# A change to a kernel

A Trainium2 kernel in Tile. Each change is traced through the code before it is run; then its result is given, and at the end why.

## The inputs

From the reference program:

~~~python
D_MODEL = 1024
BATCH = 1
SEQ = 512
DEPTH = 1
DEC_BATCH = 1
DEC_SEQ = 1024
PAST_LEN = 128
D_MIX = D_MODEL
D_ATTN = D_MIX // 2
D_POOL = D_MIX - D_ATTN
HEAD_DIM = 64
N_HEADS = D_ATTN // HEAD_DIM
N_KV_HEADS = 2
GROUP = N_HEADS // N_KV_HEADS
D_Q = N_HEADS * HEAD_DIM
D_KV = N_KV_HEADS * HEAD_DIM
POOL_WINDOWS = (2, 4, 8, 16)
N_POOL_GROUPS = len(POOL_WINDOWS)
POOL_GROUP_DIM = D_POOL // N_POOL_GROUPS
D_IN = D_Q + 2 * D_KV + D_POOL
D_FF = 4 * D_MODEL
GRID_W = 64
ROPE_THETA = 10000.0
Q_BLOCK = 128
EPS = 1e-6
N_MOD = 6
kernel_name = "hymba_attn_pool_encoder"
_first_inputs = setup_inputs
_drawn_inputs = setup_inputs
def setup_inputs(seed: int = 0) -> dict:
    key = jax.random.key(seed)
    ks = jax.random.split(key, 20)
    f32 = jnp.float32
    def nrm(k, shape, scale):
        return jax.random.normal(k, shape, f32) * scale
    def gain(k, shape):
        return 1.0 + 0.02 * jax.random.normal(k, shape, f32)
    return {
        "x_prompt": nrm(ks[0], (BATCH, SEQ, D_MODEL), 1.0),
        "x_sample": nrm(ks[1], (DEC_BATCH, DEC_SEQ, D_MODEL), 1.0),
        "c_prompt": nrm(ks[2], (BATCH, D_MODEL), 1.0),
        "c_sample": nrm(ks[3], (DEC_BATCH, D_MODEL), 1.0),
        "w_ada": nrm(ks[4], (DEPTH, D_MODEL, N_MOD * D_MODEL), 0.5 * D_MODEL ** -0.5),
        "b_ada": nrm(ks[5], (DEPTH, N_MOD * D_MODEL), 0.01),
        "g_pre_mix": gain(ks[6], (DEPTH, D_MODEL)),
        "g_post_mix": gain(ks[7], (DEPTH, D_MODEL)),
        "g_pre_mlp": gain(ks[8], (DEPTH, D_MODEL)),
        "g_post_mlp": gain(ks[9], (DEPTH, D_MODEL)),
        "w_in": nrm(ks[10], (DEPTH, D_MODEL, D_IN), D_MODEL ** -0.5),
        "g_q": gain(ks[11], (DEPTH, HEAD_DIM)),
        "g_k": gain(ks[12], (DEPTH, HEAD_DIM)),
        "w_pool": nrm(ks[13], (DEPTH, N_POOL_GROUPS, POOL_GROUP_DIM, POOL_GROUP_DIM), POOL_GROUP_DIM ** -0.5),
        "pool_scale": gain(ks[14], (DEPTH, D_POOL)),
        "w_out": nrm(ks[15], (DEPTH, D_MIX, D_MODEL), D_MIX ** -0.5),
        "w_ff1": nrm(ks[16], (DEPTH, D_MODEL, D_FF), D_MODEL ** -0.5),
        "w_ff2": nrm(ks[17], (DEPTH, D_FF, D_MODEL), D_FF ** -0.5),
    }
def setup_inputs(seed=0):
    import zlib
    import numpy as np
    out = dict(_first_inputs(seed))
    spreads = {}
    factors = {'b_ada': 3.901,
     'g_pre_mix': 8.0,
     'g_post_mix': 23.143,
     'g_pre_mlp': 98.729,
     'g_post_mlp': 105.773,
     'g_q': 118.64,
     'g_k': 121.396,
     'pool_scale': 68.161}
    for name, (base, spread) in spreads.items():
        noise = np.random.default_rng([zlib.crc32(name.encode()), seed]).standard_normal(out[name].shape)
        drawn = base * np.exp(spread * noise) if base else spread * noise
        out[name] = __import__('jax').numpy.asarray(drawn.astype(out[name].dtype))
    for name, factor in factors.items():
        out[name] = (out[name] * factor).astype(out[name].dtype)
    return out
def setup_inputs(seed=0):
    import zlib
    import numpy as np
    out = dict(_drawn_inputs(seed))
    spreads = {}
    factors = {'g_pre_mlp': 2.675, 'g_post_mlp': 2.771, 'g_q': 8.0, 'g_k': 8.0}
    for name, (base, spread) in spreads.items():
        noise = np.random.default_rng([zlib.crc32(name.encode()), seed]).standard_normal(out[name].shape)
        drawn = base * np.exp(spread * noise) if base else spread * noise
        out[name] = __import__('jax').numpy.asarray(drawn.astype(out[name].dtype))
    for name, factor in factors.items():
        out[name] = (out[name] * factor).astype(out[name].dtype)
    return out
~~~

## The kernel

This version passes the check below. Parts that the changes do not touch are left out, as marked.

~~~python
from contextlib import ExitStack
import concourse.bass as bass
import concourse.tile as tile
from concourse import mybir
from concourse._compat import with_exitstack
F32 = mybir.dt.float32
F32R = mybir.dt.float32r
I32 = mybir.dt.int32
BF16 = mybir.dt.bfloat16
AF = mybir.ActivationFunctionType
AL = mybir.AluOpType
AX = mybir.AxisListType
PSUM = bass.MemoryType.PSUM
KB = 8
NFB = 32
# ... lines 16 to 19 left out
def weave(fg, bgs):
    credit = [0.0] * len(bgs)
    for _ in fg:
        for i, (bg, rate) in enumerate(bgs):
            credit[i] += rate
            while credit[i] >= 1.0:
                credit[i] -= 1.0
                next(bg, None)
def drain(g):
    for _ in g:
        pass
def chain(*gs):
    for g in gs:
        yield from g
@with_exitstack
def hymba_encoder_layer(ctx, tc, xp, xs, ns_, vec, gqk, rope, edge, ident_in, w_ada_c,
                        w_in_k, w_in, w_pool, w_out, w_ff1, w_ff2, yp, ys):
    nc = tc.nc
    T = {0: 512, 1: 1024}
    NH = {0: 1, 1: 2}
    X = {0: xp, 1: xs}
    Y = {0: yp, 1: ys}
    def open_pool(name, bufs=1, **kw):
        g = tc.tile_pool(name=name, bufs=bufs, reuse_waits="tile", **kw)
        p = g.__enter__()
        return p, (lambda: g.__exit__(None, None, None))
    def open_each(prefix, n, **kw):
        ps = [open_pool(f"{prefix}{i}", **kw) for i in range(n)]
        def close():
            for _, c in reversed(ps):
                c()
        return [p for p, _ in ps], close
    const = ctx.enter_context(tc.tile_pool(name="const", bufs=1))
    rpool = ctx.enter_context(tc.tile_pool(name="rpool", bufs=2))
# ... lines 54 to 67 stand in the diff
    vt = const.tile([128, NV], F32, name="vt")
    dma(vt, vec)
    ident = const.tile([128, 128], F32, name="ident")
    dma(ident, ident_in)
    ones = const.tile([128, 128], F32, name="ones")
    nc.vector.memset(ones, 1.0)
    mod = const.tile([128, 48, 2], F32, name="mod")
    a_mix = const.tile([128, KB, 2], F32, name="a_mix")
    a_mlp = const.tile([128, KB, 2], F32, name="a_mlp")
    gg_mix = const.tile([128, KB, 2], F32, name="gg_mix")
    gg_mlp = const.tile([128, KB, 2], F32, name="gg_mlp")
    edge_t = const.tile([128, 4, 2, 8], F32, name="edge_t")
    wp = const.tile([128, 4, 128], F32, name="wp")
    def bvec(off, n):
        return vt[:, off:off + n].unsqueeze(2).to_broadcast([128, n, 2])
    sc = const.tile([128, 2, KB], F32, name="sc")
    cvt = vt[:, V_C:V_C + 16].rearrange("p (c k) -> p c k", c=2)
    nc.scalar.activation(out=sc, in_=cvt, func=AF.Exp, scale=-1.0)
    nc.vector.tensor_scalar(sc, sc, 1.0, None, op0=AL.add)
    nc.vector.reciprocal(sc, sc)
    nc.vector.tensor_tensor(sc, sc, cvt, AL.mult)
    def load_raw(src, n=1024):
        r = rpool.tile([128, 1024], F32, tag="raw", name="raw")
        dma(r[:, :n], src)
        return r
    wp_ = [None]
    def load_w(src, n=1024, dst=None):
        r = load_raw(src, n)
        if dst is None:
            fh, fl = (wp_[0].tile([128, 1024], F32R, tag=t, name=t)[:, :n] for t in ("wh", "wl"))
        else:
            fh, fl = dst()
        nc.scalar.activation(out=fh, in_=r[:, :n], func=AF.Copy)
        nc.vector.tensor_tensor(fl, r[:, :n], fh.bitcast(F32), AL.subtract)
        return tuple(f.rearrange("p (k m) -> p k m", m=128) for f in (fh, fl))
    w_seq = []
    w_ready = []
    AHEAD = 2
    def next_w():
        while w_seq and len(w_ready) < AHEAD + 1:
            w_ready.append(load_w(*w_seq.pop(0)))
        return w_ready.pop(0)
    def mm_tile():
        return ps_mm.tile([128, 512], F32, tag="mm", name="mm")
    def block(ps, wh, wl, acts, ks=range(KB)):
        for i, k in enumerate(ks):
            ah, al = acts[k]
            nc.tensor.matmul(ps, lhsT=wh[:, k, :], rhs=ah, start=(i == 0), stop=False)
            nc.tensor.matmul(ps, lhsT=wh[:, k, :], rhs=al, start=False, stop=False)
            nc.tensor.matmul(ps, lhsT=wl[:, k, :], rhs=ah, start=False, stop=(i == len(ks) - 1))
            if i % 2 or i == len(ks) - 1:
                yield
    def rsqrt_small(out, ms, shape, pool, tag):
        t = pool.tile(shape, F32, tag=tag + "t", name="rs_t")
        nc.vector.tensor_scalar(out.bitcast(I32), ms.bitcast(I32), -0.5, MAGIC, op0=AL.mult, op1=AL.add)
        for _ in range(3):
            nc.vector.tensor_tensor(t, out, out, AL.mult)
            nc.vector.scalar_tensor_tensor(t, t, -0.5, ms, op0=AL.mult, op1=AL.mult)
            nc.vector.scalar_tensor_tensor(out, t, 1.5, out, op0=AL.add, op1=AL.mult)
    def norm_bc(ms, n=4):
        rs = st_p.tile([128, n], F32, tag="nv_rs", name="nv_rs")
        rsqrt_small(rs, ms, [128, n], st_p, "nv")
# ... lines 130 to 133 left out
        rt = st_p.tile([128, n * 128], F32, tag="nv_R", name="nv_R")
        nc.scalar.activation(out=rt, in_=r, func=AF.Copy)
        return rt
    def square_sums(m, sq, first, last):
        n = m.shape[1]
        for j in range(n):
            nc.tensor.matmul(m[:, j, :], lhsT=sq[:, j * 128:(j + 1) * 128], rhs=ones,
                             start=first and j == 0, stop=last and j == n - 1)
    def sums_tile(n=4):
        return ps_m.tile([128, n, 128], F32, tag="m", name="nv_m")
    def norm_sums(m):
        n = m.shape[1]
        ms = st_p.tile([128, n], F32, tag="nv_ms", name="nv_ms")
        nc.vector.tensor_scalar(ms, m[:, :, 0], 1.0 / 1024.0, EPS, op0=AL.mult, op1=AL.add)
        return norm_bc(ms, n)
    def norm_vec(sqs):
        m = sums_tile(sqs[0].shape[1] // 128)
        for i, sq in enumerate(sqs):
            square_sums(m, sq, i == 0, i == len(sqs) - 1)
        return norm_sums(m)
    def sumsq_add(ss, src, m, eng):
        sq = ss if m == 0 else st_p.tile([128, 512], F32, tag="sq", name="sq")[:, :src.shape[-1]]
        nc.scalar.activation(out=sq, in_=src, func=AF.Square)
        if 0 < m < KB - 1:
            eng.tensor_tensor(ss, ss, sq, AL.add)
        return sq
    def modulate(xt, R, a, sh, hh, hl, pin=False, eng=None):
        (eng or nc.vector).tensor_tensor(xt, xt, R, AL.mult)
        ins = nc.scalar.activation(out=xt, in_=xt, func=AF.Identity, bias=sh, scale=a)
        if pin:
            tc.keep_in_program_order(ins)
        nc.scalar.activation(out=hh, in_=xt, func=AF.Copy)
        nc.vector.tensor_tensor(hl, xt, hh.bitcast(F32), AL.subtract)
    def gemv_part(c, jb, r, cb, out):
        return nc.vector.tensor_tensor_reduce(out=out, in0=r, in1=cb, op0=AL.mult, op1=AL.add,
                                              scale=1.0, scalar=0.0, accum_out=mod[:, jb, c:c + 1])
    def mod_mix(c, k):
        mc = mod[:, k:k + 9:8, c]
        nc.vector.tensor_tensor(mc, mc, vt[:, V_B + k:V_B + k + 9:8], AL.add)
        nc.vector.scalar_tensor_tensor(a_mix[:, k, c:c + 1], mod[:, 8 + k, c:c + 1], 1.0,
                                       vt[:, V_GPM + k:V_GPM + k + 1], op0=AL.add, op1=AL.mult)
    def gemv_done(c, j0):
        mc = mod[:, j0:j0 + 8, c]
        nc.vector.tensor_tensor(mc, mc, vt[:, V_B + j0:V_B + j0 + 8], AL.add)
# ... lines 178 to 184 left out
    def gemv_cols(c, cb, lo=16, hi=48, pool=None):
        late = []
# ... lines 187 to 204 left out
        for hf in range(2):
# ... lines 206 to 215 left out
    pq, pq_close = open_pool("pq", side="right")
    pd, pd_close = open_pool("pd", side="right")
    pc, pc_close = open_each("pc", 3, side="right")
    pa, pa_close = open_pool("pa")
# ... lines 220 to 259 left out
    def raw_tile():
        return rpool.tile([128, 1024], F32, tag="raw", name="raw")
    def make_h(c, hf, pool):
        R = R_t[c, hf]
# ... lines 264 to 273 left out
        for k in range(KB):
            if hf == 0:
                mod_mix(c, k)
            hh = pool[k].tile([128, 512], F32R, name=f"hh{hf}_{k}")
            hl = pool[k].tile([128, 512], F32R, name=f"hl{hf}_{k}")
# ... lines 279 to 281 left out
            modulate(x2[:, k % 2], R, a_mix[:, k, c:c + 1], mod[:, k, c:c + 1], hh, hl,
                     eng=nc.gpsimd if hf and k > 3 else nc.vector)
            h_t[c, hf, k] = (hh, hl)
            yield
    def evac(ps, t=None):
        t = st_p.tile([128, 512], F32, tag="ss", name="xT") if t is None else t
# ... lines 288 to 294 left out
    def qk_post(c, hf, xT, blk):
# ... lines 296 to 299 left out
        sq = st_p.tile([128, 512], F32, tag="sq", name="sqh")
# ... lines 301 to 313 left out
        t2 = tmp("t2", "t2")
# ... lines 315 to 321 left out
        hl = inp.tile([128, 2, 512], F32R, tag="rh", name="rh", bufs=2)
        nc.scalar.activation(out=hl[:, 0], in_=tt, func=AF.Copy)
        nc.vector.tensor_tensor(hl[:, 1], tt, hl[:, 0].bitcast(F32), AL.subtract)
        sl = slice(hf * 512, (hf + 1) * 512)
# ... lines 326 to 348 left out
    def u_load(g, f, u):
        lo, hi = (8, 528) if f == 0 else (0, 520)
# ... lines 351 to 384 left out
            po = st_p.tile([128, 512], F32, tag="sq", name="po")
# ... lines 386 to 389 left out
    def in_proj_p():
# ... lines 391 to 396 left out
        ss = st_p.tile([128, 512], F32, tag="ss", name="ss")
# ... lines 398 to 401 left out
        for k in range(KB):
            if k == 0:
                nc.scalar.activation(out=ss, in_=hp[k], func=AF.Square)
            else:
                sq = st_p.tile([128, 512], F32, tag="sq", name="sq")
                nc.scalar.activation(out=sq, in_=hp[k], func=AF.Square)
                nc.vector.tensor_tensor(ss, ss, sq, AL.add)
        R = norm_vec([ss])
        late = []
# ... lines 411 to 415 left out
        for k in range(KB):
            g = []
            for jb in (k, 8 + k):
# ... lines 419 to 421 left out
                ins = gemv_part(0, jb, r, cb0, junk)
# ... lines 423 to 451 left out
        for g in range(1, 4):
            w = pc[3 - g].tile([128, 8, 128], F32, name=f"pu{g}")
            dma(w, w_in[6 + g].rearrange("p k m -> p (k m)"))
            ps = mm_tile()
# ... lines 456 to 466 left out
    def in_proj_s():
        pend = []
        ws = {}
        for blk, hf in [(b, f) for f in range(2) for b in S_IN[:3]] + [(b, f) for b in S_IN[3:] for f in range(2)]:
            if hf == 0:
                ws[blk] = next_w()
            wh, wl = ws[blk]
            ps = mm_tile()
# ... lines 475 to 488 left out
    def attention(c, pool):
# ... lines 490 to 494 left out
        def qk(u, h):
# ... lines 496 to 524 left out
            else:
                nc.vector.tensor_scalar(pr, pr, den, None, op0=AL.mult)
            state[u][h] = pr
        def tr(u, h, f):
            pr = state[u][h]
            t = ps_t.tile([128, 4, 128], F32, tag="t", name="pT")
            for k in range(4):
                nc.tensor.transpose(t[:, k, :], pr[:, (4 * f + k) * 128:(4 * f + k + 1) * 128], ident)
            hi = state[u]["ph"][:, 4 * f:4 * f + 4, h, :]
            lo = state[u]["pl"][:, 4 * f:4 * f + 4, h, :]
            nc.scalar.activation(out=hi, in_=t, func=AF.Copy)
            nc.vector.tensor_tensor(lo, t, hi.bitcast(F32), AL.subtract)
        def pv(u):
            qb, j = units[u]
            kv = j // 2
            st = state.pop(u)
            x = ps_x.tile([128, 2, 128], F32, tag="x", name="x")
            for k in range(nkb):
# ... lines 543 to 545 left out
                if k % 4 == 3:
                    yield
            ao = pool.tile([128, 2, 128], F32, tag="ao", name="ao", bufs=2)
            nc.scalar.activation(out=ao, in_=x, func=AF.Copy)
            put(a_d[c][j].rearrange("h p d t -> (p d) h t")[:, :, qb * 128:(qb + 1) * 128], ao)
        nu = len(units)
        for i in range(2 * nu + 3):
            if i < 2 * nu:
                qk(i // 2, i % 2)
                yield
            if 1 <= i <= 2 * nu:
                for f in range(ns):
                    tr((i - 1) // 2, (i - 1) % 2, f)
                    yield
            if i >= 3 and i % 2 == 1:
                yield from pv((i - 3) // 2)
    ss_t = {}
    acc = {}
    hb = {}
    ring = [[], 0]
    land_ = [None, 0]
    def land():
        return land_[0].tile([128, 512], F32, tag="x", name="x", bufs=land_[1])
    def pair():
        pools, n = ring
        ring[1] += 1
        n %= sum(b for _, b in pools)
        for i, (pool, b) in enumerate(pools):
            if n < b:
                return tuple(pool.tile([128, 512], F32R, tag=f"f{t}{i}", name=f"f{t}", bufs=b) for t in "hl")
            n -= b
    def hi_lo(c, hf):
        return [(t[:, 0], t[:, 1]) for t in hb[c, hf]]
    def out_proj(c, hf):
        sl = slice(hf * 512, (hf + 1) * 512)
        acts = {}
        for k in (4, 5, 6, 7, 0, 1, 2, 3):
            if k < 4:
                if k < 2:
                    r, r2 = acc[c, hf][2 * k:2 * k + 2]
                else:
                    t = raw_tile()
                    r, r2 = t[:, 0:512], t[:, 512:1024]
                for p, z in enumerate((r, r2)):
                    for h in range(2):
                        dma(z[h * 64:h * 64 + 64], a_d[c][k, h, p, :, sl])
                nc.gpsimd.tensor_tensor(r, r, r2, AL.add)
            else:
                r = acc[c, hf][k]
                dma(r, p_d[c][k - 4, :, sl])
            hh, hl = pair()
            nc.scalar.activation(out=hh, in_=r, func=AF.Copy)
            nc.vector.tensor_tensor(hl, r, hh.bitcast(F32), AL.subtract)
            acts[k] = (hh, hl)
        yield
        ss = st_p.tile([128, 512], F32, tag="ss", name="ss")
        for m in range(KB):
            wh, wl = next_w()
            ps = mm_tile()
            yield from block(ps, wh, wl, acts, ks=(4, 5, 6, 7, 0, 1, 2, 3))
            nc.scalar.activation(out=acc[c, hf][m], in_=ps, func=AF.Copy)
            sq = sumsq_add(ss, acc[c, hf][m], m, nc.gpsimd)
        ss_t[c, hf] = ss, sq
    def out_post(c, hf):
        sl = slice(hf * 512, (hf + 1) * 512)
        R = norm_vec(ss_t[c, hf])
        yield
        sqs = []
        if c == 0:
            sums = sums_tile()
        else:
            ss = st_p.tile([128, 512], F32, tag="ss", name="ss2")
        for m in range(KB):
            mx = acc[c, hf][m]
            xt = land()
            dma(xt, X[c][m, :, sl])
            nc.vector.scalar_tensor_tensor(mx, mx, gg_mix[:, m, c:c + 1], R, op0=AL.mult, op1=AL.mult)
            (nc.gpsimd if c == 0 and m in (3, 5, 7) else nc.vector).tensor_tensor(mx, mx, xt, AL.add)
            put(x1_d[c][m, :, sl], mx)
            if c == 0:
                nc.scalar.activation(out=xt, in_=mx, func=AF.Square)
                sqs.append(xt)
                if m > 1:
                    square_sums(sums, sqs[m - 2], m == 2, False)
            else:
                sq = sumsq_add(ss, mx, m, nc.gpsimd)
            yield
        if c == 0:
            for m in (KB - 2, KB - 1):
                square_sums(sums, sqs[m], False, m == KB - 1)
            R2 = norm_sums(sums)
# ... lines 637 to 712 stand in the diff
        steps = range(0, KB, g)
        xts = {}
        def load(m):
            xts[m] = land()
            dma(xts[m].rearrange("p (m t) -> p m t", m=g), x1_d[c][m:m + g, :, sl].rearrange("m p t -> p m t"))
        for m in steps[:lands]:
            load(m)
        R = norm_vec(sqs)
        yield
        for m in steps:
            if m not in xts:
                load(m)
            for i in range(g):
                a = acc[c, hf][m + i][:, t0:t0 + n]
                xt = xts[m][:, i * n:i * n + n]
                out = a if g == 1 else xt
                gg = gg_mlp[:, m + i, c:c + 1]
                if (m + i) % (2 if g == 1 else 3) == 1:
                    nc.scalar.activation(out=a, in_=a, func=AF.Copy, scale=gg)
                    nc.gpsimd.tensor_tensor(a, a, R, AL.mult)
                    nc.gpsimd.tensor_tensor(out, a, xt, AL.add)
                else:
                    nc.vector.scalar_tensor_tensor(a, a, gg, R, op0=AL.mult, op1=AL.mult)
                    nc.vector.tensor_tensor(out, a, xt, AL.add)
                yield
                yield
            dma(Y[c][m:m + g, :, sl].rearrange("m p t -> p m t"),
                (a if g == 1 else xts[m]).rearrange("p (m t) -> p m t", m=g))
    posts = []
    rest = []
    def run_posts():
        while posts:
            for _ in posts.pop(0):
                yield
    cb1 = pa.tile([128, 1024], F32, name="cb1")
    ip = in_proj_p()
    for _ in range(20):
        next(ip)
    setup_rest()
    weave(ip, [(chain(pre_norm(0), pre_norm(1)), 0.32)])
    for z in (pb_close, pa_close, pc_close, pd_close):
        z()
    wpool = ctx.enter_context(tc.tile_pool(name="wpool", bufs=3, reuse_waits="tile"))
    wp_[0] = wpool
    hs, hs_close = open_each("hs", 2 * KB)
# ... lines 758 to 768 stand in the diff
            yield
    weave(chain(first_w(1), make_h(1, 0, hs0), first_w(2)), [(rest[0], 0.5)])
    drain(rest[0])
    pq_close()
    drain(make_h(1, 1, hs1))
    att0, att0_close = open_pool("att0", side="right")
    bg = attention(0, att0)
    gv = gemv_cols(0, cb0, 16, 40, inp)
    gv = chain([0] * 5, gv)
    bg = chain([0] * 6, bg)
    weave(in_proj_s(), [(bg, 1.2), (gv, 0.28)])
    drain(bg)
    drain(gv)
    att0_close()
    attp_close()
    inp_close()
    hs_close()
# ... lines 786 to 795 stand in the diff
    land_[:] = f0, 4
    att1, att1_close = open_pool("att1", side="right")
    bg = attention(1, att1)
    cb = f0.tile([128, 1056], F32, name="cb")
    weave(out_proj(0, 0), [(bg, 0.5)])
    def gemv_rest():
        make_cb(0, cb[:, 0:1024])
        yield from gemv_cols(0, cb[:, 0:1024], 40)
        make_cb(1, cb[:, 0:1024])
        yield from gemv_cols(1, cb[:, 0:1024])
        for g in range(4):
            yield from u_post(1, g, (cb[:, 0:528], cb[:, 528:1056]))
# ... lines 808 to 848 stand in the diff
def _layout(i):
    import numpy as np
    def a(name):
        return np.asarray(i[name])
    def cols(v):
        return v.reshape(-1, 128).T
    def xt(v):
        return v[0].T.reshape(8, 128, -1)
    def stat(w):
        k, m = w.shape
        return w.reshape(k // 128, 128, m // 128, 128).transpose(2, 1, 0, 3)
    w_ada = a("w_ada")[0]
    w_in = a("w_in")[0]
    rows = (np.arange(1024) // 64).astype(np.float32)
    colp = (np.arange(1024) % 64).astype(np.float32)
    inv = (np.float32(1.0) / (np.float32(10000.0) ** (np.arange(16, dtype=np.float32) / np.float32(16)))).astype(np.float32)
    ang = np.concatenate([rows[:, None] * inv, colp[:, None] * inv], axis=1).astype(np.float32)
# ... lines 866 to 873 left out
    out = {
        "xp": xt(a("x_prompt")), "xs": xt(a("x_sample")),
        "ns_": a("x_sample")[0].reshape(8, 128, 1024),
        "vec": np.concatenate([cols(a(n)[0]) for n in ("g_pre_mix", "g_post_mix", "g_pre_mlp", "g_post_mlp",
                                                       "pool_scale", "b_ada", )]
                              + [cols(a("c_prompt")[0]), cols(a("c_sample")[0])], axis=1),
# ... lines 880 to 885 left out
        "w_out": stat(a("w_out")[0]), "w_ff1": stat(a("w_ff1")[0]), "w_ff2": stat(a("w_ff2")[0]),
    }
    return {k: np.ascontiguousarray(v) for k, v in out.items()}
def kernel(**inputs):
    import numpy as np
    import concourse.bacc as bacc
    from concourse.bass_utils import run_bass_kernel_spmd
# ... lines 893 to 895 left out
    for n in _ORDER:
        feed[f"in_{n}"] = arrs[n]
        args.append(nc.dram_tensor(f"in_{n}", arrs[n].shape, mybir.dt.from_np(arrs[n].dtype), kind="ExternalInput").ap())
    for n, t in (("yp", 512), ("ys", 1024)):
        args.append(nc.dram_tensor(f"out_{n}", (8, 128, t), F32, kind="ExternalOutput").ap())
# ... lines 901 to 904 left out
    return tuple(np.ascontiguousarray(res[f"out_{n}"].reshape(1024, t).T[None])
                 for n, t in (("yp", 512), ("ys", 1024)))
~~~

## The check

Each version is built for the chip and then run in the instruction-level simulator with its race detector on. The run must end, and the outputs must be finite and agree with the reference within bounds. A version can fail by a data race, a semaphore race, a deadlock, NaN or inf, wrong values, a read of memory that it has not written, or a refusal by the build. The simulator fills memory that was never written with NaN and refuses most reads of bytes that still belong to an earlier tile. Tile gives a tile its slot at its first write; tiles of one tag take their slots in the order in which the code first writes them, while other ready work may be reordered; a deadlock over slots is found when the kernel is built.

## Change 1, to the kernel above

~~~diff
--- before.py
+++ after.py
@@ -54,14 +54,17 @@
     st_p = ctx.enter_context(tc.tile_pool(name="stats", bufs=2))
     dram = ctx.enter_context(tc.tile_pool(name="dram", bufs=1, space=bass.MemoryType.DRAM))
     ps_mm = ctx.enter_context(tc.tile_pool(name="ps_mm", bufs=2, space=PSUM))
-    ps_s = ctx.enter_context(tc.tile_pool(name="ps_s", bufs=1, space=PSUM))
-    ps_t = ctx.enter_context(tc.tile_pool(name="ps_t", bufs=2, space=PSUM))
-    ps_x = ctx.enter_context(tc.tile_pool(name="ps_x", bufs=1, space=PSUM))
     ps_m = ctx.enter_context(tc.tile_pool(name="ps_m", bufs=1, space=PSUM))
+    ps_s, ps_s_close = open_pool("ps_s", space=PSUM)
+    ps_t, ps_t_close = open_pool("ps_t", bufs=2, space=PSUM)
+    ps_x, ps_x_close = open_pool("ps_x", space=PSUM)
     q_d = {c: dram.tile([4, 64, 2, 2, T[c]], F32, name=f"q_d{c}") for c in (0, 1)}
     a_d = {c: dram.tile([4, 2, 2, 64, T[c]], F32, name=f"a_d{c}") for c in (0, 1)}
     p_d = {c: dram.tile([4, 128, T[c]], F32, name=f"p_d{c}") for c in (0, 1)}
     u_d = dram.tile([4, 128, 1024], F32, name="u_d")
+    f_d = dram.tile([7, 14, 128, 512], F32, name="f_d")
+    fl_d = dram.tile([2, 4, 128, 512], F32, name="fl_d")
+    s1_d = dram.tile([16, 128, 512], F32, name="s1_d")
     x1_d = {c: dram.tile([8, 128, T[c]], F32, name=f"x1_d{c}") for c in (0, 1)}
     dma = nc.sync.dma_start
     put = nc.scalar.dma_start
@@ -637,76 +640,379 @@
         else:
             R2 = norm_vec([ss, sq])
         yield
+        if c == 1 and hf == 1:
+            yield from combine_h(R2)
+            return
         for m, (hh, hl) in enumerate(hi_lo(c, hf)):
-            modulate(acc[c, hf][m], R2, a_mlp[:, m, c:c + 1], mod[:, 24 + m, c:c + 1], hh, hl, pin=c == 1 and hf == 1)
-            yield
-    def ffn_ops(c, groups, split):
-        allh = [(hf, 0, 512) for hf in range(NH[c])]
+            modulate(acc[c, hf][m], R2, a_mlp[:, m, c:c + 1], mod[:, 24 + m, c:c + 1], hh, hl)
+            yield
+    def ffn_ops(groups):
         ops = []
         g0 = done = 0
-        def ff1(fb, hfs):
-            ops.append(((w_ff1[fb],), fb, None, hfs))
         for gi, G in enumerate(groups):
             first, last = gi == 0, gi == len(groups) - 1
-            if first and split:
-                for h in allh:
-                    for fb in range(G):
-                        ff1(fb, [h])
-                done = G
             while done < min(g0 + G + 1, NFB):
-                ff1(done, allh)
+                ops.append(((w_ff1[done],), done, None))
                 done += 1
-            if last and split:
-                for h in allh[:-1] + [(NH[c] - 1, 0, 256), (NH[c] - 1, 256, 256)]:
-                    for m in range(KB):
-                        w = None
-                        if h[0] == 0:
-                            w = (w_ff2[m, :, g0:g0 + G, :], G * 128) + \
-                                ((lambda m=m: tuple(hb[c, 0][m][:, i, :G * 128] for i in range(2)),) if m > 2 else ())
-                        ops.append((w, None, (m, g0, G, first, last), [h]))
-            else:
-                for m in range(KB):
-                    ops.append(((w_ff2[m, :, g0:g0 + G, :], G * 128), None, (m, g0, G, first, last), allh))
+            for m in range(KB):
+                ops.append(((w_ff2[m, :, g0:g0 + G, :], G * 128), None, (m, g0, G, first, last)))
             g0 += G
         return ops
-    def ffn(c, pool, ops, fin, last_group):
+    def sumsq_last(c, hf, m, t0, n, fin):
+        a = acc[c, hf][m][:, t0:t0 + n]
+        if m == 0 and t0 == 0:
+            ss_t[c, hf] = st_p.tile([128, 512], F32, tag="ss", name="ssf")
+        ss = ss_t[c, hf][:, t0:t0 + n]
+        sq = sumsq_add(ss, a, m, nc.vector)
+        if m == KB - 1:
+            fin((c, hf, [ss, sq], t0, n))
+    def ffn(c, ops, fin):
         f_t = {}
-        kept = {}
-        for w, fb, cols, hfs in ops:
-            if w is None:
-                wh, wl = kept[cols[0]]
+        for w, fb, cols in ops:
+            wh, wl = next_w()
+            ps = mm_tile()
+            if fb is not None:
+                yield from block(ps, wh, wl, hi_lo(c, 0))
+                r = land()
+                fh, fl = pair()
+                nc.scalar.activation(out=r, in_=ps, func=AF.Relu)
+                nc.scalar.activation(out=fh, in_=r, func=AF.Square)
+                nc.gpsimd.tensor_tensor(r, r, r, AL.mult)
+                nc.vector.tensor_tensor(fl, r, fh.bitcast(F32), AL.subtract)
+                f_t[fb] = (fh, fl)
+                continue
+            m, g0, G, first, last = cols
+            a = acc[c, 0][m]
+            yield from block(ps, wh, wl, [f_t[g0 + i] for i in range(G)], range(G))
+            if first:
+                nc.scalar.activation(out=a, in_=ps, func=AF.Copy)
             else:
-                wh, wl = next_w()
-            for hf, t0, n in hfs:
+                nc.vector.tensor_tensor(a, a, ps, AL.add)
+            if last:
+                sumsq_last(c, 0, m, 0, 512, fin)
+    P1, P2, P5, P6, P3, P7, P4 = range(7)
+    SGROUPS = ((0, 4), (8, 4), (16, 3), (22, 3))
+    LAST0 = 28
+    PAIRS = [(g0 + i, g0 + G + i) for g0, G in SGROUPS for i in range(G)] + [(28, 30), (29, 31)]
+    NE = 6
+    hop = {}
+    stage_ = [None]
+    def stage():
+        return stage_[0].tile([128, 512], F32, tag="x", name="x", bufs=12)
+    def prod(ps, w, b, start=True):
+        wh, wl = w
+        n = len(b)
+        for k, (bh, bl) in enumerate(b):
+            for i, (x, y) in enumerate(((wh, bh), (wh, bl), (wl, bh))):
+                nc.tensor.matmul(ps, lhsT=x[:, k, :], rhs=y, start=start and k == i == 0,
+                                 stop=k == n - 1 and i == 2, skip_group_check=not start)
+            if k % 2 or k == n - 1:
+                yield
+    def split(hi, lo, x, eng=None):
+        nc.scalar.activation(out=hi, in_=x, func=AF.Copy)
+        (eng or nc.vector).tensor_tensor(lo, x, hi.bitcast(F32), AL.subtract)
+    def combine_h(R2):
+        a0, a1 = acc[1, 0], acc[1, 1]
+        for k in range(4):
+            for m in (k, k + 4):
+                nc.vector.tensor_tensor(a1[m], a1[m], R2, AL.mult)
+                ins = nc.scalar.activation(out=a1[m], in_=a1[m], func=AF.Identity, bias=mod[:, 24 + m, 1:2],
+                                           scale=a_mlp[:, m, 1:2])
+                tc.keep_in_program_order(ins)
+            b11, b21, b12, b22 = a0[k], a0[k + 4], a1[k], a1[k + 4]
+            yield
+            def put_op(p, x, eng=None):
+                t = hop[p][k]
+                split(t[:, 0], t[:, 1], x, eng)
+            nc.vector.tensor_tensor(b11, b12, b11, AL.subtract)
+            t2 = stage()
+            put_op(P5, b11)
+            nc.vector.tensor_tensor(t2, b22, b11, AL.subtract)
+            yield
+            put_op(P6, t2)
+            nc.gpsimd.tensor_tensor(b12, b22, b12, AL.subtract)
+            put_op(P3, b22)
+            yield
+            nc.gpsimd.tensor_tensor(b21, b21, t2, AL.subtract)
+            put_op(P7, b12)
+            yield
+            hop[P4].append(eb[k].tile([128, 2, 512], F32R, tag="a", name="hT"))
+            put_op(P4, b21)
+            yield
+    def hops(p):
+        return [(t[:, 0], t[:, 1]) for t in hop[p]]
+    wt = []
+    def w_half(n=512):
+        if not wt:
+            wt.extend(wp_[0].tile([128, 1024], F32R, tag=t, name=t) for t in ("wh", "wl"))
+            return tuple(t[:, :n] for t in wt)
+        h = tuple(t[:, 512:512 + n] for t in wt)
+        wt.clear()
+        return h
+    def w_whole(x):
+        wt.clear()
+        h, l = (wp_[0].tile([128, 1024], F32R, tag=t, name=t) for t in ("wh", "wl"))
+        split(h, l, x)
+        return [tuple(f[:, i * 512:(i + 1) * 512].rearrange("p (k m) -> p k m", m=128) for f in (h, l))
+                for i in range(2)]
+    def ff1_weights(fa, fb, early, late):
+        ra = load_raw(w_ff1[fa])
+        if not late:
+            p1, p2 = w_whole(ra)
+            yield P1, p1
+            yield P2, p2
+        if early:
+            return
+        rb = load_raw(w_ff1[fb])
+        a11, a12, a21, a22 = ra[:, 0:512], ra[:, 512:1024], rb[:, 0:512], rb[:, 512:1024]
+        s12 = s_tile()
+        s43 = s_tile()
+        nc.gpsimd.tensor_tensor(s12[:, 0:512], a21, a22, AL.add)
+        nc.gpsimd.tensor_tensor(s12[:, 512:1024], s12[:, 0:512], a11, AL.subtract)
+        p5, p6 = w_whole(s12)
+        yield P5, p5
+        yield P6, p6
+        nc.gpsimd.tensor_tensor(s43[:, 0:512], a12, s12[:, 512:1024], AL.subtract)
+        nc.gpsimd.tensor_tensor(s43[:, 512:1024], a11, a21, AL.subtract)
+        p3, p7 = w_whole(s43)
+        yield P3, p3
+        yield P7, p7
+        h, l = (wp_[0].tile([128, 1024], F32R, tag=t, name=t)[:, :512] for t in ("wh", "wl"))
+        split(h, l, a22)
+        yield P4, tuple(f.rearrange("p (k m) -> p k m", m=128) for f in (h, l))
+    n_s = [0]
+    def s_tile():
+        n_s[0] += 1
+        return ed[n_s[0] % 4].tile([128, 1024], F32, tag="a", name="sw")
+    def ff1_s():
+        seq = [(e, True, False) for e in range(NE)] + [(i, False, i < NE) for i in range(len(PAIRS))]
+        gens = [(i, ff1_weights(*PAIRS[i], early, late)) for i, early, late in seq]
+        ready = {}
+        order = []
+        for i, early, late in seq:
+            ps = [P1, P2] if early else ([] if late else [P1, P2]) + [P5, P6, P3, P7, P4]
+            order += [(i, p, early, late) for p in ps]
+        for n in range(len(order) - 1):
+            if order[n][1] == P4 and order[n + 1][1] in (P1, P5):
+                order[n], order[n + 1] = order[n + 1], order[n]
+        made = [0]
+        def prepare(upto):
+            while gens and made[0] < upto:
+                i, g = gens[0]
+                got = next(g, None)
+                if got is None:
+                    gens.pop(0)
+                    continue
+                ready[i, got[0]] = got[1]
+                made[0] += 1
+        bank = {}
+        s = {}
+        f = {}
+        def square(x, src):
+            nc.scalar.activation(out=x, in_=src, func=AF.Relu)
+            nc.vector.tensor_tensor(x, x, x, AL.mult)
+        for n, (i, p, early, late) in enumerate(order):
+            prepare(n + 4)
+            w = ready.pop((i, p))
+            if p in (P1, P6):
+                if p == P1 or late:
+                    bank[i, "a"] = ps_f.tile([128, 512], F32, tag="a", name="pa", bufs=3)
+            if p == P5:
+                bank[i, "c"] = ps_f.tile([128, 512], F32, tag="c", name="pc", bufs=2)
+            ps = mm_tile() if p == P2 else bank[i, "c" if p in (P5, P3) else "a"]
+            first = p in (P1, P2, P5) or (p == P6 and late)
+            yield from prod(ps, w, hops(p), first)
+            if p == P1:
+                s[1] = stage()
+                nc.scalar.activation(out=s[1], in_=ps, func=AF.Copy)
+                if early:
+                    dma(s1_d[i], s[1])
+            if p == P2:
+                c11 = stage()
+                nc.vector.tensor_tensor(c11, ps, s[1], AL.add)
+                square(c11, c11)
+                f[i, 0] = c11
+                if early:
+                    dma(f_dst(i, P1), c11)
+            if p == P5:
+                s[5] = stage()
+                if late:
+                    s["l", i] = stage()
+                    dma(s["l", i], s1_d[i])
+                    nc.vector.tensor_tensor(s[5], ps, s["l", i], AL.add)
+                else:
+                    nc.scalar.activation(out=s[5], in_=ps, func=AF.Copy)
+            if p == P6:
+                s[2] = stage()
+                if late:
+                    nc.vector.tensor_tensor(s[2], ps, s["l", i], AL.add)
+                else:
+                    nc.scalar.activation(out=s[2], in_=ps, func=AF.Copy)
+            if p == P3:
+                if late:
+                    pass
+                c12 = stage()
+                nc.vector.tensor_tensor(c12, ps, s[2], AL.add)
+                square(c12, c12)
+                f[i, 1] = c12
+            if p == P7:
+                c22 = stage()
+                nc.vector.tensor_tensor(c22, ps, s[5], AL.add)
+                square(c22, c22)
+                f[i, 3] = c22
+            if p == P4:
+                c21 = stage()
+                if late:
+                    nc.vector.tensor_tensor(c21, ps, s.pop(("l", i)), AL.add)
+                    square(c21, c21)
+                else:
+                    square(c21, ps)
+                f[i, 2] = c21
+                ff2_factors(i, late, *(f.pop((i, q), None) for q in range(4)))
+    def f_dst(i, p):
+        return f_d[p, i]
+    def ff2_factors(i, late, f11, f12, f21, f22):
+        if i >= 14:
+            for q, x in enumerate((f11, f12, f21, f22)):
+                dma(fl_d[i - 14, q], x)
+            return
+        if late:
+            f11 = stage()
+            dma(f11, f_d[P1, i])
+        else:
+            dma(f_d[P1, i], f11)
+        dma(f_d[P2, i], f21)
+        dma(f_d[P3, i], f22)
+        t1, t2, t4 = stage(), stage(), stage()
+        nc.gpsimd.tensor_tensor(t1, f12, f11, AL.subtract)
+        dma(f_d[P5, i], t1)
+        nc.gpsimd.tensor_tensor(f12, f22, f12, AL.subtract)
+        dma(f_d[P7, i], f12)
+        nc.gpsimd.tensor_tensor(t2, f22, t1, AL.subtract)
+        dma(f_d[P6, i], t2)
+        nc.gpsimd.tensor_tensor(t4, f21, t2, AL.subtract)
+        dma(f_d[P4, i], t4)
+    def ff2_s(pools, fin):
+        fop, wra, wrb, wrx, accp = pools
+        Q = {(p, j): accp[p * 4 + j].tile([128, 512], F32, name=f"q{p}_{j}") for p in range(7) for j in range(4)}
+        ra, rb, rx, fo = {}, {}, {}, {}
+        steps = [(g, p, j) for g in range(len(SGROUPS)) for p in range(7) for j in range(4)]
+        base = [sum(G for _, G in SGROUPS[:g]) for g in range(len(SGROUPS))]
+        def load_a(g, j, which):
+            if g == len(SGROUPS):
+                return
+            g0, G = SGROUPS[g]
+            m, pool, d = (2 * j, wra, ra) if which == "a" else (2 * j + 1, wrb, rb)
+            t = pool[j].tile([128, 1024], F32, name=f"wr{which}{j}")[:, :2 * G * 128]
+            dma(t.rearrange("p (k m) -> p k m", m=128), w_ff2[m, :, g0:g0 + 2 * G, :])
+            d[g, j] = t
+        def quads(g, j):
+            n = SGROUPS[g][1] * 128
+            return ra[g, j][:, :n], ra[g, j][:, n:], rb[g, j][:, :n], rb[g, j][:, n:]
+        def sums(g, j):
+            a11, a12, a21, a22 = quads(g, j)
+            n = SGROUPS[g][1] * 128
+            s1 = wrx[j].tile([128, 512], F32, name=f"wx{j}")[:, :n]
+            rx[g, j] = s1
+            nc.gpsimd.tensor_tensor(s1, a21, a22, AL.add)
+            nc.gpsimd.tensor_tensor(a21, a11, a21, AL.subtract)
+            nc.gpsimd.tensor_tensor(a11, s1, a11, AL.subtract)
+            nc.gpsimd.tensor_tensor(a12, a12, a11, AL.subtract)
+        ready = {}
+        todo = list(steps)
+        def prepare(n):
+            while todo and len(ready) < n:
+                g, p, j = todo.pop(0)
+                n_ = SGROUPS[g][1] * 128
+                src = rx[g, j] if p == P5 else (rb if p in (P7, P4) else ra)[g, j]
+                src = src if p == P5 else src[:, n_:] if p in (P2, P3, P4) else src[:, :n_]
+                h, l = w_half(n_)
+                split(h, l, src)
+                ready[g, p, j] = tuple(f.rearrange("p (k m) -> p k m", m=128) for f in (h, l))
+        fseq = [(g, p, i) for g in range(len(SGROUPS)) for p in range(7) for i in range(0, SGROUPS[g][1], 2)]
+        def load_f():
+            if not fseq:
+                return
+            g, p, i = fseq.pop(0)
+            n = min(2, SGROUPS[g][1] - i)
+            r = raw_tile()[:, :n * 512]
+            b = base[g] + i
+            dma(r.rearrange("p (i t) -> p i t", i=n), f_d[p, b:b + n].rearrange("i p t -> p i t"))
+            t = fop.tile([128, 2, 1024], F32R, tag="f", name="fo", bufs=6)
+            split(t[:, 0, :n * 512], t[:, 1, :n * 512], r)
+            fo.setdefault((g, p), []).extend((t[:, 0, q * 512:(q + 1) * 512], t[:, 1, q * 512:(q + 1) * 512])
+                                             for q in range(n))
+        for j in range(4):
+            load_a(0, j, "a")
+        load_f()
+        load_f()
+        for j in range(4):
+            load_a(0, j, "b")
+        for n, (g, p, j) in enumerate(steps):
+            if p == P2:
+                sums(g, j)
+            if p == P7:
+                load_a(g + 1, j, "a")
+            if p == P1 and g:
+                load_a(g, j, "b")
+            prepare(4)
+            if j in (0, 2):
+                load_f()
+            ps = mm_tile() if n % 3 == 0 else ps_f.tile([128, 512], F32, tag="a", name="pq", bufs=3)
+            yield from prod(ps, ready.pop((g, p, j)), fo[g, p])
+            q = Q[p, j]
+            if g == 0:
+                nc.scalar.activation(out=q, in_=ps, func=AF.Copy)
+            else:
+                nc.vector.tensor_tensor(q, q, ps, AL.add)
+            if g == len(SGROUPS) - 1:
+                yield from combine(p, j, Q)
+        for j in range(4):
+            acc[1, 0][2 * j], acc[1, 0][2 * j + 1] = Q[P2, j], Q[P4, j]
+            acc[1, 1][2 * j], acc[1, 1][2 * j + 1] = Q[P3, j], Q[P5, j]
+    def combine(p, j, Q):
+        def add(o, a, b):
+            nc.gpsimd.tensor_tensor(Q[o, j], Q[a, j], Q[b, j], AL.add)
+        if p == P2:
+            add(P2, P1, P2)
+        if p == P6:
+            add(P6, P1, P6)
+            add(P1, P6, P5)
+        if p == P3:
+            add(P3, P1, P3)
+        if p == P7:
+            add(P7, P6, P7)
+            add(P5, P7, P5)
+        if p == P4:
+            add(P4, P7, P4)
+        yield
+    def ff2_last(fop, kp, fin):
+        fo = {}
+        for i in range(2):
+            for hf in range(2):
+                r = raw_tile()
+                dma(r.rearrange("p (i t) -> p i t", i=2), fl_d[i, hf::2].rearrange("i p t -> p i t"))
+                t = fop.tile([128, 2, 1024], F32R, tag="f", name="fo", bufs=6)
+                split(t[:, 0], t[:, 1], r)
+                for q in range(2):
+                    fo[hf, i + 2 * q] = (t[:, 0, q * 512:(q + 1) * 512], t[:, 1, q * 512:(q + 1) * 512])
+        wk = {}
+        def load_k(m):
+            r = load_raw(w_ff2[m, :, LAST0:NFB, :], 512)[:, :512]
+            t = kp.tile([128, 2, 512], F32R, name=f"wk{m}")
+            split(t[:, 0], t[:, 1], r)
+            wk[m] = tuple(t[:, q].rearrange("p (k m) -> p k m", m=128) for q in range(2))
+        load_k(0)
+        load_k(1)
+        for hf, t0, n in ((0, 0, 512), (1, 0, 256), (1, 256, 256)):
+            for m in range(KB):
+                if hf == 0 and m + 2 < KB:
+                    load_k(m + 2)
                 ps = mm_tile()[:, :n]
-                if fb is not None:
-                    yield from block(ps, wh, wl, hi_lo(c, hf))
-                    r = land() if c == 0 else pool.tile([128, 512], F32, tag="r", name="r", bufs=2)
-                    fh, fl = pair()
-                    nc.scalar.activation(out=r, in_=ps, func=AF.Relu)
-                    nc.scalar.activation(out=fh, in_=r, func=AF.Square)
-                    nc.gpsimd.tensor_tensor(r, r, r, AL.mult)
-                    nc.vector.tensor_tensor(fl, r, fh.bitcast(F32), AL.subtract)
-                    f_t[fb, hf] = (fh, fl)
-                    continue
-                m, g0, G, first, last = cols
-                if last and (m, hf) == (0, 0):
-                    last_group()
-                sl = slice(t0, t0 + n)
-                a = acc[c, hf][m][:, sl]
-                yield from block(ps, wh, wl, [tuple(f[:, sl] for f in f_t[g0 + i, hf]) for i in range(G)], range(G))
-                if first:
-                    nc.scalar.activation(out=a, in_=ps, func=AF.Copy)
-                else:
-                    nc.vector.tensor_tensor(a, a, ps, AL.add)
-                if last:
-                    kept[m] = wh, wl
-                    if m == 0 and t0 == 0:
-                        ss_t[c, hf] = st_p.tile([128, 512], F32, tag="ss", name="ssf")
-                    ss = ss_t[c, hf][:, sl]
-                    sq = sumsq_add(ss, a, m, nc.vector)
-                    if m == KB - 1:
-                        fin((c, hf, [ss, sq], t0, n))
+                yield from prod(ps, wk[m], [tuple(x[:, t0:t0 + n] for x in fo[hf, k]) for k in range(4)])
+                a = acc[1, hf][m][:, t0:t0 + n]
+                nc.vector.tensor_tensor(a, a, ps, AL.add)
+                sumsq_last(1, hf, m, t0, n, fin)
     def finish(c, hf, sqs, t0=0, n=512, lands=4):
         sl = slice(hf * 512 + t0, hf * 512 + t0 + n)
         g = 512 // n
@@ -758,11 +1064,9 @@
     hs0, hs1 = hs[8:14] + hs[0:2], hs[2:8] + hs[14:16]
     w_seq += [(w_in[b],) for b in S_IN]
     w_seq += [(w_out[m],) for m in range(KB)]
-    p_ops = ffn_ops(0, [7, 7, 6, 6, 6], False)
+    p_ops = ffn_ops([7, 7, 6, 6, 6])
     w_seq += [op[0] for op in p_ops]
     w_seq += [(w_out[m],) for _ in range(2) for m in range(KB)]
-    s_ops = ffn_ops(1, [5, 5, 5, 5, 4, 4, 4], True)
-    w_seq += [op[0] for op in s_ops if op[0]]
     def first_w(n):
         for _ in range(n):
             w_ready.append(load_w(*w_seq.pop(0)))
@@ -786,10 +1090,11 @@
     def hb_tiles(pools, name):
         return [p.tile([128, 2, 512], F32R, name=f"{name}{i}") for i, p in enumerate(pools)]
     def acc_tiles(pools, name):
-        return [p.tile([128, 512], F32, name=f"{name}{i}") for i, p in enumerate(pools)]
+        ts = [p.tile([128, 2, 512], F32, tag="a", name=f"{name}{i}") for i, p in enumerate(pools)]
+        return [ts[m % 4][:, m // 4] for m in range(KB)]
     ea, ea_close = open_each("ea", KB)
-    eb, eb_close = open_each("eb", KB)
-    hb[0, 0] = hb[1, 1] = hb_tiles(ea, "hA")
+    eb, eb_close = open_each("eb", 4)
+    hb[0, 0] = hb[1, 0] = hb_tiles(ea, "hA")
     acc[0, 0] = acc[1, 1] = acc_tiles(eb, "accA")
     f0, f0_close = open_pool("f0")
     ring[:] = [(f0, 8)], 0
@@ -808,41 +1113,57 @@
     gv = gemv_rest()
     fin = []
     weave(out_post(0, 0), [(bg, 1.4)])
-    weave(ffn(0, f0, p_ops, fin.append, lambda: None), [(bg, 1.0), (gv, 0.35)])
+    weave(ffn(0, p_ops, fin.append), [(bg, 1.0), (gv, 0.35)])
     drain(bg)
     drain(gv)
     att1_close()
     attc_close()
     f0_close()
+    for z in (ps_x_close, ps_t_close, ps_s_close):
+        z()
+    ps_f = ctx.enter_context(tc.tile_pool(name="ps_f", bufs=1, space=PSUM, reuse_waits="tile"))
+    ed, ed_close = open_each("ed", 4)
+    f1, f1_close = open_pool("f1")
     fa, fa_close = open_pool("fa", side="right")
-    ed, ed_close = open_each("ed", KB, side="right")
-    fb, fb_close = open_pool("fb", side="right")
-    ec, ec_close = open_each("ec", KB)
-    f1, f1_close = open_pool("f1")
-    hb[1, 0] = hb_tiles(ec, "hB")
     acc[1, 0] = acc_tiles(ed, "accB")
-    ring[:] = [(fa, 8), (fb, 4)], 0
-    land_[:] = f1, 4
+    ring[:] = [(fa, 12)], 0
+    stage_[0] = f1
+    land_[:] = f1, 12
     weave(out_proj(1, 0), [(finish(*fin.pop()), 0.7)])
     weave(out_proj(1, 1), [(out_post(1, 0), 0.6)])
+    fa_close()
+    et, et_close = open_each("et", 16, side="right")
+    hop[P1], hop[P2] = hb[1, 0][:4], hb[1, 0][4:]
+    for n, p in enumerate((P5, P6, P3, P7)):
+        hop[p] = [et[4 * n + k].tile([128, 2, 512], F32R, name=f"h{p}_{k}") for k in range(4)]
+    hop[P4] = []
     op = out_post(1, 1)
+    for _ in ff1_s():
+        next(op, None)
+    drain(op)
+    et_close()
+    for z in (f1_close, ed_close, eb_close, ea_close):
+        z()
+    fop, fop_close = open_pool("fop")
+    wra, wra_close = open_each("wra", 4)
+    wrb, wrb_close = open_each("wrb", 4)
+    wrx, wrx_close = open_each("wrx", 4)
+    accp, accp_close = open_each("accp", 28, side="right")
+    drain(ff2_s((fop, wra, wrb, wrx, accp), None))
+    for z in (wrx_close, wrb_close, wra_close):
+        z()
+    kp, kp_close = open_pool("kp")
+    f2, f2_close = open_pool("f2")
+    land_[:] = f2, 8
     fin = []
-    right = [fb_close]
-    def last_group():
-        right.pop()()
-        fx, fx_close = open_pool("fx", side="right")
-        right.append(fx_close)
-        land_[:] = fx, 8
     def finished(a):
         fin.append(finish(*a, lands=8))
-    for _ in chain(ffn(1, f1, s_ops, finished, last_group), [0]):
-        next(op, None)
+    for _ in chain(ff2_last(fop, kp, finished), [0]):
         if fin and next(fin[0], 1) == 1:
             fin.pop(0)
-    drain(op)
     for f in fin:
         drain(f)
-    for z in (f1_close, ec_close, right[0], ed_close, fa_close, eb_close, ea_close):
+    for z in (f2_close, kp_close, fop_close, accp_close):
         z()
 _ORDER = ["xp", "xs", "ns_", "vec", "gqk", "rope", "edge", "ident", "w_ada_c", "w_in_k", "w_in", "w_pool",
           "w_out", "w_ff1", "w_ff2"]
~~~

### Trace

1. Hunks in order.
- PSUM pools: `ps_s`, `ps_t` and `ps_x` become closable pools opened after `ps_m`. New DRAM tiles are `f_d`, `fl_d` and `s1_d`.
- `out_post(1, 1)` now ends in `combine_h(R2)`. `ffn_ops` and `ffn` serve only stream 0. The sample FFN becomes seven-product block multiplication in `ff1_s` and `ff2_s`, plus `ff2_last`, with `hop`, `stage`, `prod`, `s_tile`, `combine`.
- Weight list: `s_ops` leaves `w_seq`.
- `acc_tiles` packs two blocks per tile, tag "a". `eb` shrinks to 4 pools, and `hb[1, 0]` takes over `ea`.
- Tail: the three PSUM pools close and `ps_f` opens (tag "a" 3, tag "c" 2). Then `ed`, `f1`, `fa`, `et`, `fop`, `wra`, `wrb`, `wrx`, `accp`, `kp` and `f2` open and close around the new phases.

2. PSUM after the change. `ps_f` asks for 3 + 2 banks, `ps_mm` holds 2 and `ps_m` 1, so 8 of the 8 banks that the Trainium skill's PSUM page gives. Every `ps_f` tile is [128, 512] F32, exactly 2 KiB, one bank. This closes on the counts.

3. `prod` with `start=False`. For one early/late pair, the late P6 has `first = ... or (p == P6 and late)`, so it starts its new "a" bank, and P7 and P4 accumulate into it. P5 starts "c" and P3 adds to it. For a full pair, P1 starts "a", then P6, P7 and P4 add; P2 has its own `mm_tile`. The swap moves the next pair's P5 or P1 before the current P4, in another slot of the tag ("c" has 2, "a" has 3). Per the PSUM page, a first matmul clears bits over its own bank, and live groups have separate banks. `if p in (P1, P6)` with `p == P1 or late` allocates once per group. This closes.

4. Weight algebra in `ff1_weights`: S1 = a21+a22, S2 = S1-a11, S4 = a12-S2, S3 = a11-a21. Factors in `combine_h`: T1 = b12-b11, T2 = b22-T1, T3 = b22-b12, and b21-T2 for P4 with a22. Full Winograd has c21 = P1+P6+T3 product minus a22(T2-b21), which is a plus sign with b21-T2. The signs agree: c11 = P1+P2, c12 = P1+P6+P5+P3, where "c" carries P5 then P5+P3 and `s[2]` carries P1+P6, giving the sum. c22 is P1+P6+P7 (bank "a") + P5 in `s[5]`. In the late case P1 is missing from the bank, but `s[5]` gets `s["l", i]` added, and so do `s[2]` and c21. This closes.

5. Interleaving of `combine_h` with `ff1_s`. The driver is `for _ in ff1_s(): next(op, None)`, and `op` is a fresh `out_post(1, 1)`. Who writes each `hop` tile before `prod` reads it?
- `hop[P1], hop[P2] = hb[1, 0][:4], hb[1, 0][4:]` are written by `out_post(1, 0)`. It has 1 + 8 + 1 + 8 = 18 yields, and runs under `weave(out_proj(1, 1), ..., 0.6)`. `out_proj` yields 1 + 8·4 = 33 times, which earns 19 steps. The 18 yields are covered, and all eight `modulate` calls lie before the 18th. This closes.
- `hop[P5]`, P6, P3 and P7 are allocated in `et` but written only by `put_op` in `combine_h`.

6. Yields of `ff1_s`. `prod` has n = 4 and `if k % 2 or k == n - 1: yield`, so it yields at k = 1 and k = 3: two per product. The inner generators consumed by `prepare` do not pass their yields outward. The first part of `order` is `(e, True, False) for e in range(NE)` with NE = 6 and `[P1, P2]`, so 12 products and 24 yields. The swap touches only a P4 followed by P1 or P5, so nothing among the first 13 entries moves. Entry 12 is (0, P5, late). Its k = 0, 1 matmuls are emitted after 24 calls of `next(op)`, and its k = 2, 3 matmuls after 25.

7. Yields of `op`. Call 1 ends at the yield after `R = norm_vec(...)`. Calls 2 to 9 end at the yields for m = 0..7. Call 10 ends at the yield after `R2`. `combine_h` then yields five times per k: after the modulation, after P5, after P6 and P3, after P7, after P4. So `put_op(P5, b11)` for k runs in call 10 + 5k + 2: calls 12, 17, 22 and 27.

8. Comparison. P5 k = 0 and 1 are read after call 24 and written in 12 and 17: good. k = 2 is read after call 25 and written in 22: good. k = 3 is read after call 25 but written in call 27. The lines `nc.tensor.matmul(ps, lhsT=x[:, k, :], rhs=y, ...)` for k = 3 therefore name `et[3]`'s tile two calls before any instruction writes it.

9. Recheck for a missed yield. `op` has no earlier `next`. The loop over `m` in `out_post` has one yield, and the c == 1 branch adds none. Could a later write satisfy the reads? Dependencies are recorded from the access history in code order, so a read traced before the write gets no read-after-write edge; the later write instead waits for the read. The matmul operands are thus unwritten bytes. Nor can `et[3]`'s earlier bytes help: they belonged to closed `fa` tiles.

10. P6 is entry 13: its second half is emitted after call 27, while `put_op(P6, t2)` for k = 3 is in call 28. That is a second miss, by one. P3 (entry 14) has its halves after calls 28 and 29, with its k = 3 written in 28: good. P7 comes after all 30 calls, and P4 later still, with `hop[P4]` holding four entries.

11. `s_tile` in `ed` against `accB`. At n = 9, `prepare(13)` creates the first `sw` in `ed[1]`, after 18 calls; `accB1` is still used in calls 19 and 20. The `sw` write waits for `accB1`'s release, and those later accesses do not need `sw`. The pinned activations of k = 2 and k = 3 come in calls 21 and 26. The first needs nothing that `accB1` blocks, and `s43` in `ed[2]` (after 22 calls) needs calls up to 25, before the pin in 26. No cycle appears.

12. P4's `hT` reuses `eb[k]`, tag "a". `b12` and `b22` are last read in P7's and P3's `put_op`, before the append, and `b21` lives in `ed`. This closes.

13. `ff2_s` briefly: `sums` at P2 rewrites a21, a11 and a12 in place. P1's split (a11) and P2's (a12) have to be traced first. `prepare(4)` keeps four ready, so before step (g, P2, j) items up to P2 index j-1 plus 3 ahead are prepared; `ready` held four, one popped. At P2, j = 0, the prepared items are P1 0..3 only, because the last `prepare` ran before the pop of P1 j = 3, covering P1 3 and P2 0..2. P2 of j is thus split before `sums(g, j)`. This closes.

14. Weighing. The fault met first is the P5, k = 3 matmul reading `hop[P5][3]` two steps before its first write. It lies in code order, so it holds on every schedule; P6 repeats it. The space of the new pools together with the older ones cannot be totalled exactly from the printed lines. A build that rejects a read of a slotless tile, or a stall over its slot, is the lesser possibility. The forecast is a read of memory not yet written.

Verdict before the run: it reads memory that it has not written, or goes out of bounds (chance of passing: 6 in 100).

### Result

The version read memory that it had not written, or went out of bounds.

~~~text
RuntimeError: Attempt to read data for sbuf tensor h2_3_9510 (id: 1412) accessed memory that's potentially conflicting with
  - fl_8982 (line 578, id: 1342)
~~~

## Trying a fix

Step 8 of the trace found this: `h2_3_9510` is `hop[P5][3]`, and `fl_8982` is an earlier tile of `fa` on its bytes. Step 10 finds the same slip at P6. The second operand generator needs a head start of at least two calls.

~~~diff
--- before.py
+++ after.py
@@ -1139,4 +1139,6 @@
     hop[P4] = []
     op = out_post(1, 1)
+    for _ in range(4):
+        next(op)
     for _ in ff1_s():
         next(op, None)
~~~

With four calls in hand, the P5 reads of k = 3 follow call 29 and its write stays in call 27; the P6 reads follow call 31 against call 28. P3, P7 and P4 gain the same margin. No tile or bank is added. The pins only move earlier relative to the `sw` tiles, so no new cycle is expected. Left over are the unprinted space totals and phases after this one, which the first fault may have hidden. Chance of passing: 77 in 100.

The patched version passed the check.

The run confirms that four calls of `next(op)` ahead of the loop close the reads; the patched version was not run on a chip. It cures the fault. Two calls would do, since P5 lacks two and P6 one, so the other two are spare. It traces the first four calls ahead of the early products instead of between them. The count is fixed, so a smaller `NE` would need a new one. `op` ends after 30 calls, so the forecast's "follow call 31" means all of them.

## Why change 1 failed

The deciding rule is code order: Tile takes its edges from the accesses traced so far, and the simulator refuses most reads of bytes that still belong to an earlier tile. Before the change, `ffn` with `split` ran five blocks of `hi_lo(1, 0)` first, 20 yields, and `out_post(1, 1)` had 18, so every operand of the second half was written before its first read.

A chip would be harmed too (not run): nothing makes that matmul wait for its operand, so it would multiply by stale bytes.

The trace in hindsight. The forecast was right, and steps 6 to 8 decided it.

One step is false in its words. Step 13 says "the prepared items are P1 0..3 only"; at P2, j = 0, P2 0..2 are already split, as its own next clause says, and its conclusion stands.

Step 10's second miss is real in the code, and the patched version lacks it. The failing version reached a simulated read, and a deadlock over slots is found at the build, so step 11's finding of no cycle held there. The patched version was built and ran as well, with the pinned activations four calls earlier.

To carry over. Where one generator writes operands that another reads, count both sides' yields to the write and the first read of every piece of each operand: in Tile a read traced before its write is not ordered behind it.
